# A change to a kernel

A Trainium2 kernel in raw Bass. Each change is traced through the code before it is run; then its result is given, and at the end why.

## The inputs

From the reference program:

~~~python
D_MODEL = 1024
BATCH = 1
SEQ = 512
DEPTH = 2
DEC_BATCH = 8
DEC_SEQ = 16
PAST_LEN = 256
CHUNK = 64
D_CONV = 512
N_CONV_HEADS = 8
CONV_WIDTH = 3
D_POOL = 512
POOL_WINDOWS = (2, 4, 8, 16)
N_POOL_GROUPS = len(POOL_WINDOWS)
POOL_GROUP = D_POOL // N_POOL_GROUPS
POOL_STATE = max(POOL_WINDOWS) - 1
D_MIX = D_CONV + D_POOL
D_IN = 3 * D_CONV + D_POOL
D_FF = 2816
N_MEM = 256
N_XHEADS = 4
XHEAD_DIM = D_MODEL // N_XHEADS
EPS = 1e-6
kernel_name = "hybrid_conv_pool_streaming_encoder_step"
_drawn_inputs = setup_inputs
def setup_inputs(seed: int = 0) -> dict:
    key = jax.random.key(seed)
    ks = jax.random.split(key, 24)
    nrm = lambda k, shape, s: jax.random.normal(k, shape, jnp.float32) * s
    return {
        "x_prompt": nrm(ks[0], (BATCH, SEQ, D_MODEL), 1.0),
        "x_sample": nrm(ks[1], (DEC_BATCH, DEC_SEQ, D_MODEL), 1.0),
        "mem_prompt": nrm(ks[2], (BATCH, N_MEM, D_MODEL), 1.0),
        "cache_mem_k": nrm(ks[3], (DEPTH, DEC_BATCH, N_MEM, N_XHEADS, XHEAD_DIM), 1.0),
        "cache_mem_v": nrm(ks[4], (DEPTH, DEC_BATCH, N_MEM, N_XHEADS, XHEAD_DIM), 1.0),
        "state_conv": nrm(ks[5], (DEPTH, DEC_BATCH, CONV_WIDTH - 1, D_CONV), 1.0),
        "state_pool": nrm(ks[6], (DEPTH, DEC_BATCH, POOL_STATE, D_POOL), 1.0),
        "ffn_norm": 1.0 + nrm(ks[7], (DEPTH, 2, D_MODEL), 0.05),
        "ffn_w_in": nrm(ks[8], (DEPTH, 2, D_MODEL, 2 * D_FF), D_MODEL ** -0.5),
        "ffn_w_out": nrm(ks[9], (DEPTH, 2, D_FF, D_MODEL), D_FF ** -0.5),
        "mix_norm": 1.0 + nrm(ks[10], (DEPTH, D_MODEL), 0.05),
        "mix_w_in": nrm(ks[11], (DEPTH, D_MODEL, D_IN), D_MODEL ** -0.5),
        "conv_w": nrm(ks[12], (DEPTH, CONV_WIDTH, D_CONV), CONV_WIDTH ** -0.5),
        "pool_w": nrm(ks[13], (DEPTH, N_POOL_GROUPS, POOL_GROUP, POOL_GROUP), POOL_GROUP ** -0.5),
        "pool_scale": 1.0 + nrm(ks[14], (DEPTH, D_POOL), 0.05),
        "mix_w_out": nrm(ks[15], (DEPTH, D_MIX, D_MODEL), D_MIX ** -0.5),
        "xattn_norm": 1.0 + nrm(ks[16], (DEPTH, D_MODEL), 0.05),
        "mem_norm": 1.0 + nrm(ks[17], (DEPTH, D_MODEL), 0.05),
        "xattn_wq": nrm(ks[18], (DEPTH, D_MODEL, D_MODEL), D_MODEL ** -0.5),
        "xattn_wkv": nrm(ks[19], (DEPTH, D_MODEL, 2 * D_MODEL), D_MODEL ** -0.5),
        "xattn_wo": nrm(ks[20], (DEPTH, D_MODEL, D_MODEL), D_MODEL ** -0.5),
        "final_norm": 1.0 + nrm(ks[21], (D_MODEL,), 0.05),
    }
def setup_inputs(seed=0):
    import zlib
    import numpy as np
    out = dict(_drawn_inputs(seed))
    spreads = {}
    factors = {'xattn_norm': 8.0}
    for name, (base, spread) in spreads.items():
        noise = np.random.default_rng([zlib.crc32(name.encode()), seed]).standard_normal(out[name].shape)
        drawn = base * np.exp(spread * noise) if base else spread * noise
        out[name] = __import__('jax').numpy.asarray(drawn.astype(out[name].dtype))
    for name, factor in factors.items():
        out[name] = (out[name] * factor).astype(out[name].dtype)
    return out
~~~

## The kernel

This version passes the check below. Parts that the changes do not touch are left out, as marked.

~~~python
import concourse.bass as bass
from concourse import mybir
from contextlib import ExitStack
D = 1024
P = 128
DEPTH = 2
TP, NB, TD = 512, 8, 16
T = TP + NB * TD
HT = T // 2
DC = 512
DFF = 2816
NMEM = 256
NH = 4
CW = 3
PS = 15
EPS = 1e-6
KC = D // P
# ... lines 18 to 21 left out
G_FFN, G_NEXT, G_MIX, G_ATT, G_MEM, G_PSCALE, G_CONV = (0, 8), 16, 24, 32, 40, 48, 52
# ... lines 23 to 39 left out
N_PRO = 8
# ... lines 41 to 49 left out
GROW_IN = dict(item_ready=4, item_done=4, w_hi=4, w_ready=4, raw_full0=16, raw_full1=16, gate_silu=2,
               hid_f32=2, hid_hi=2, hid_ready=2)
GROW_OUT = dict(item_ready=4, item_done=4, w_hi=4, w_ready=4, raw_full0=16, raw_full1=16)
GROW_BLOCKS = dict(w_ready=4, raw_full0=16, raw_full1=16)
GROW_PAIR = dict(k_turned=4, k_copied=4, scores_done=4, q_placed=1, nmax_dec=1, dec_exp=1, p_scaled=1, p_turned=1, p_placed=1,
                 raw_used=2, o_copied=1, o_turned=1, o_hi=1, o_placed=1, raw_full0=32, raw_full1=32, a_step=1,
                 v_step=5)
GROW_LAYER = dict(item_ready=N_LAYER, item_done=N_LAYER, w_hi=192, w_ready=192, raw_full0=56 * 16,
                  raw_full1=56 * 16, gate_silu=44, hid_f32=52, hid_hi=60, hid_ready=60, xn_hi=32, x_sq=32,
                  xn_ready=32, sq_added=28, recip_done=4, rstd_ready=4, par_ready=1, misc_loaded=48, pw_hi=1,
# ... lines 60 to 64 left out
class Counts:
    def __init__(self, eng, sems, settled, settles=False):
        self.settled = settled
        self.eng, self.sems, self.n, self.turns, self.last, self.settles = eng, sems, {}, [], None, settles
# ... lines 69 to 74 left out
    def take(self, name, n=1):
        self.n[name] = self.n.get(name, 0) + n
        self.eng.wait_ge(self.sems[name], self.value(name))
        if self.settles:
            self.settle()
    def settle(self):
        self.eng.sem_inc(self.settled, 1)
    def note(self, name, n=1):
        self.n[name] = self.n.get(name, 0) + n
    def did(self, name):
        self.note(name)
        self.last = name
    def own(self):
        if self.last:
            self.eng.wait_ge(self.sems[self.last], self.value(self.last))
    def loop(self, lo, hi, grow):
        return Turns(self, lo, hi, grow)
class Turns:
    def __init__(self, counts, lo, hi, grow):
        self.c, self.lo, self.hi, self.grow = counts, lo, hi, grow
    def __enter__(self):
        self.c.own()
        self.c.last = None
# ... lines 98 to 107 left out
    def __exit__(self, *error):
        if error[0]:
            return False
        self.c.own()
        self.c.last = None
# ... lines 113 to 118 left out
def program(nc, x_prompt, x_sample, mem_prompt, cache_k, cache_v, state_conv, state_pool, ffn_norm,
# ... lines 120 to 126 left out
    with ctx:
        def sb(name, shape, dt=f32):
            return ctx.enter_context(nc.sbuf_tensor(name, shape, dt))
        xT = sb("xT", [P, KC, T])
# ... lines 131 to 137 left out
        Mf = sb("Mf", [P, 7040])
# ... lines 139 to 143 left out
        ident = sb("ident", [P, P])
# ... lines 145 to 147 left out
        invc = sb("invc", [P, 16])
        small = sb("small", [P, 48])
        mem_rows = memT[:, :, :].rearrange("p k m -> p (k m)").rearrange("p (c d) -> p c d", c=2)
        gain_row = Mf[:, 5 * D:6 * D]
        psum = ctx.enter_context(nc.psum_tensor("psum", [P, 4096], f32))
        tmp = [Mf[:, i * T:(i + 1) * T] for i in range(4)]
        gate, val, sq = tmp[0:2], tmp[2:4], tmp[0:2]
        PX = PS + TP + NB * (PS + 16)
        UX = 2 + TP + NB * 18
        p_ext = [Mf[:, 2580 + i * 776:2580 + i * 776 + PX] for i in range(2)]
        u_ext = [Mf[:, 4132 + i * UX:4132 + (i + 1) * UX] for i in range(2)]
        sums = [Mf[:, 0:PX], Mf[:, 4132:4132 + PX]]
        pfx_pool = Mf[:, 5448:5928].rearrange("p (g b t) -> p g b t", g=4, t=PS)
        pfx_conv = Mf[:, 5928:5992].rearrange("p (g b t) -> p g b t", g=4, t=2)
        kv_st = [Mf[:, 2560 + i * 512:2560 + (i + 1) * 512].rearrange("p (c f) -> p c f", c=2) for i in range(4)]
        prob = [Mf[:, 4608 + i * 1024:4608 + (i + 1) * 1024].rearrange("p (t m) -> p t m", t=4) for i in range(2)]
        qblk, pblk = Mf[:, 0:2176], Mf[:, 2176:4352]
        k_dec = [Mf[:, 4352 + i * 1024:4352 + (i + 1) * 1024] for i in range(2)]
        p_dec, o_dec = Mf[:, 6400:6656], Mf[:, 6656:6912]
        KTp = Xflat[:, 0:4096].rearrange("p (a k m) -> p a k m", a=2, k=KC)
        memx = Xflat[:, 4096:8192].rearrange("p (a k m) -> p a k m", a=2, k=KC)
# ... lines 169 to 175 stand in the diff
            raw_used o_copied o_turned o_hi o_placed a_step v_step gain_loaded ms_made ms_read y_turned y_made y_sent""".split()
        S = {n: ctx.enter_context(nc.semaphore(n)) for n in names}
        def slot_of(n):
            return (n + N_PRO + (SHIFT if n >= I_ATT + A_WO else 0)) % 4
        def bank(s, b, lo=0, hi=512):
            return psum[:, (2 * s + b) * 512 + lo:(2 * s + b) * 512 + hi]
        def slot(s):
            return psum[:, s * 1024:(s + 1) * 1024]
        def tok(s):
            return slot(s).rearrange("p (b t) -> p b t", b=2)[:, :, 0:HT]
        def two(ap):
            return ap.rearrange("p (b t) -> p b t", b=2)
        def samples(ap, off, n):
            return ap[:, off:off + NB * n].rearrange("p (b t) -> p b t", b=NB)
        def diag(blk, c):
            return blk[:, c * 1024:c * 1024 + 1152].rearrange("p (e s) -> p e s", s=144)[:, :, 0:16]
        def raw_half(h):
            return raw[:, (h // 2) % 2, :].rearrange("p (k n) -> p k n", n=256)[:, :, (h % 2) * P:(h % 2 + 1) * P]
        def w_half(a, h):
            return W[:, a, h % 4, :].rearrange("p (k n) -> p k n", n=P)
        def done_value(l, n):
            return l * N_LAYER + (N_PRO + n + 1)
        def hidden(a, q):
            return H[:, a, q, :] if isinstance(q, int) else H[:, a, ds(q, 1), :].rearrange("p a t -> p (a t)")
        def dec_cols(a, c, n):
            return (a[:, :, TP + n * 32:TP + (n + 1) * 32] if isinstance(n, int) else a[:, :, ds(n * 32 + TP, 32)])\
                .rearrange("p (h c) (b t) -> p c b h t", c=2, b=2)[:, c]
        block = ctx.enter_context(nc.Block())
# ... lines 204 to 213 stand in the diff
                c.note(f"raw_full{u}", 16)
            def freed():
                c.take("w_ready", 2)
            def w_in(l, w, col):
                return ffn_w_in[ds(l, 1), w, :, ds(col, 256)]
            load(0, w_in(0, 0, 0))
            load(1, w_in(0, 0, DFF))
            def ffn_loads(l, w):
                for g, (k, g0) in enumerate(zip(GROUPS, GSTART)):
                    with c.loop(1 if w == 0 and g == 0 else 0, k // 2, GROW_BLOCKS) as i:
                        for u in range(2):
                            freed()
                            load(u, w_in(l, w, i * 256 + (g0 * P + u * DFF)))
                    with c.loop(0, 2, GROW_BLOCKS) as i:
                        for u in range(2):
                            freed()
# ... lines 230 to 235 left out
            def cached(cache, l, b, u):
                sp.dma_start(raw[:, u, :].rearrange("p (c d) -> p c d", c=2),
                             cache[ds(l, 1), ds(b, 1), :, :, :].rearrange("a b (c p) h d -> p (a b c) (h d)", p=P))\
                    .then_inc(S[f"raw_full{u}"], 16)
                c.note(f"raw_full{u}", 16)
# ... lines 241 to 262 left out
                        c.take("raw_used")
                        cached(cache_k, l, n * 2 + (4 + u), u)
                for u in range(2):
                    c.take("k_turned", 2)
                    cached(cache_v, l, 4 + u, u)
                for u in range(2):
                    c.take("raw_used")
                    cached(cache_v, l, 6 + u, u)
                for u in range(2):
                    c.take("raw_used")
                    load(u, wo[ds(l, 1), :, (2 + u) * 256:(3 + u) * 256])
                ffn_loads(l, 1)
                for u in range(2):
                    freed()
                    load(u, w_in(1 - l, 0, u * DFF))
        @block.gpsimd
# ... lines 279 to 290 stand in the diff
                    return (b % 4 + 1) * (rows + 16)
                pool.wait_ge(S["item_done"], done_value(l, n))
                c.settle()
                for b in range(NB):
                    pool.dma_start(s_out[ds(l, 1), b, :, col:col + 256].rearrange("a t f -> (a t) f"),
                                   stage[end(b) - rows:end(b), b // 4, :]).then_inc(S["stage_sent"], 16)
                pool.dma_start(p_out[ds(l, 1), :, :, col:col + 256].rearrange("a b t f -> (a b t) f"),
                               stage[16 - rows:16, 2, :]).then_inc(S["stage_sent"], 16)
                c.take("stage_sent", 16 * (NB + 1))
                pool.sem_inc(S["stage_free"], 1)
            with c.loop(0, DEPTH, GROW_LAYER) as l:
                for j in range(2):
                    sent(l, I_MIX + M_SP[j], pool_s_out, pool_p_out, j * 256, PS)
                for j in range(2):
                    sent(l, I_MIX + M_SC[j], conv_s_out, conv_p_out, j * 256, 2)
                pool.wait_ge(S["hid_ready"], l * GROW_LAYER["hid_ready"] + HID_Q)
                c.settle()
                nc.gpsimd.memset(qblk, 0.0).then_inc(S["dec_zeroed"], 1)
                for items, out, i0 in ((A_KB, mem_k_out, 0), (A_VB, mem_v_out, 2)):
                    for h in range(NH):
                        pool.wait_ge(S["item_done"], done_value(l, I_ATT + items[h]))
                        c.settle()
                        pool.dma_start(out[ds(l, 1), 0, :, h, :].rearrange("a (c p) d -> p (a c) d", p=P),
                                       kv_st[i0 + h % 2]).then_inc(S["kv_sent"], 16)
                        c.take("kv_sent", 16)
                        pool.sem_inc(S["k_sent"], 1)
                nc.gpsimd.memset(pblk, 0.0).then_inc(S["dec_zeroed"], 1)
            pool.wait_ge(S["item_done"], done_value(DEPTH - 1, I_FFN[1]))
            pool.dma_start(gain_row, final_norm.partition_broadcast(P)).then_inc(S["gain_loaded"], 16)
        @block.scalar
        def _(act):
            c = Counts(act, S, S["settled_act"])
            def split(h):
                if h % 2 == 0:
                    c.take(f"raw_full{(h // 2) % 2}", 16)
# ... lines 326 to 340 stand in the diff
                c.take("recip_done")
                c.own()
                nc.scalar.activation(rstd[:, :], sqsum[:, :], ACT.Sqrt).then_inc(S["rstd_ready"], 1)
                c.did("rstd_ready")
            def hidden_hi(out, v):
                c.take("hid_f32")
                c.own()
                nc.scalar.activation(out, v, ACT.Copy).then_inc(S["hid_hi"], 1)
# ... lines 349 to 354 stand in the diff
                nc.scalar.activation(Mf[:, 5 * D:6 * D], mem_rows[:, i, :], ACT.Square,
                                     accum_out=small[:, i:i + 1]).then_inc(S["mem_sq"], 1)
                c.did("mem_sq")
            act.wait_ge(S["mem_ms"], 1)
            c.own()
# ... lines 360 to 373 stand in the diff
                    if first and e == 0:
                        rms()
                    c.take("item_done")
                    c.own()
                    nc.scalar.activation(gate[e], gate[e], ACT.Silu).then_inc(S["gate_silu"], 1)
                    c.did("gate_silu")
                    split(h0 + 4 + e)
                for e in range(2):
                    c.take("item_ready")
                    c.note("item_done")
                    hidden_hi(hidden(0, q(e)), val[e])
                    split(h0 + 6 + e)
            def update(m, h, gcol=None):
                c.take("item_ready")
                c.take("item_done")
                if gcol is not None:
                    norm_part(m, gcol)
                split(h + 4)
# ... lines 392 to 409 left out
            with c.loop(0, DEPTH, GROW_LAYER) as l:
                c.own()
                act.dma_start(mrow[:, 0, :].rearrange("p (g d) -> p g d", g=4),
                              pool_w[ds(l, 1)].rearrange("a g c d -> c (a g) d")).then_inc(S["misc_loaded"], 16)
                act.dma_start(mrow[0:NB * PS, 1, :], state_pool[ds(l, 1)].rearrange("a b t f -> (a b t) f"))\
                    .then_inc(S["misc_loaded"], 16)
                act.dma_start(mrow[0:NB * 2, 2, :], state_conv[ds(l, 1)].rearrange("a b t f -> (a b t) f"))\
                    .then_inc(S["misc_loaded"], 16)
                c.take("par_ready")
                ffn(0)
                c.take("misc_loaded", 48)
                c.own()
                nc.scalar.activation(pw[:, 0, :, :], mrow[:, 0, :].rearrange("p (g f) -> p g f", g=4), ACT.Copy)\
                    .then_inc(S["pw_hi"], 1)
                c.did("pw_hi")
                c.take("item_ready")
                c.note("item_done")
                h = H_MIX
                for kind, e in MIX_STEPS:
# ... lines 429 to 432 left out
                    if kind == "W":
                        c.own()
                        nc.scalar.activation(two(H[:, 0, 4 + e, :]), tok(slot_of(n)), ACT.Copy,
                                             scale=parl[:, G_PSCALE + e:G_PSCALE + e + 1]).then_inc(S["part_hi"], 1)
                        c.did("part_hi")
                    c.note("item_done")
# ... lines 439 to 442 left out
                    if kind in "PCVB":
                        split(h + 4)
# ... lines 445 to 447 left out
                for m in range(KC):
# ... lines 449 to 452 left out
                    c.own()
                    nc.scalar.activation(H[:, 0, m, :], val[m % 2], ACT.Copy).then_inc(S["hid_hi"], 1)
                    c.did("hid_hi")
                    split(H_Q + 4 + m)
                for k in range(KC):
                    c.own()
                    nc.scalar.activation(memx[:, 0, k, :], memT[:, k, :], ACT.Copy,
                                         scale=parl[:, G_MEM + k:G_MEM + k + 1]).then_inc(S["part_hi"], 1)
                    c.did("part_hi")
                def part_hi(out, in_):
                    c.own()
                    nc.scalar.activation(out, in_, ACT.Copy).then_inc(S["part_hi"], 1)
                    c.did("part_hi")
                h = H_KV
                for kind, e in ATT_STEPS:
                    if kind == "s":
                        continue
# ... lines 470 to 474 left out
                    if kind == "V":
                        part_hi(Vp[0][:, :, e * 256:(e + 1) * 256], two(slot(s))[:, :, 0:256])
                    if kind == "S":
                        c.take("nmax_ready")
                        for t in range(4):
                            c.own()
                            last = "exp_done" if t == 3 else "a_step"
                            o = 4 + 16 * (e % 2)
                            nc.scalar.activation(prob[e % 2][:, t, :], slot(s)[:, t * 256:(t + 1) * 256], ACT.Exp,
                                                 bias=small[:, o + t:o + t + 1], scale=1.0 / 16,
                                                 accum_out=small[:, o + 4 + t:o + 5 + t]).then_inc(S[last], 1)
                            c.did(last)
                    if kind == "T":
                        part_hi(PT[:, 0, :, :], two(slot(s)))
                    if kind == "O":
                        part_hi(H[:, 0, 2 * e:2 * e + 2, 0:TP], two(slot(s)))
                    c.note("item_done")
                    if kind in "KV":
                        split(h + 4)
                        split(h + 5)
                        h += 2
                c.take("dec_zeroed", 2)
                def copy_keys(first, halves):
                    for j in halves:
# ... lines 499 to 501 left out
                        c.own()
                        nc.scalar.activation(k_dec[j % 2], slot(j % 2), ACT.Copy).then_inc(S["k_copied"], 1)
                        c.did("k_copied")
                def exps():
                    c.take("nmax_dec")
                    c.own()
                    nc.scalar.activation(p_dec, bank(2, 0, 0, 256), ACT.Exp, bias=small[:, 40:41], scale=1.0 / 16,
                                         accum_out=small[:, 41:42]).then_inc(S["dec_exp"], 1)
                    c.did("dec_exp")
                def output_hi(n):
                    c.take("o_turned")
                    for i in range(2):
                        c.own()
                        last = "o_hi" if i else "a_step"
                        nc.scalar.activation(dec_cols(H[:, 0], i, n),
                                             bank(3, 0, i * P, (i + 1) * P).rearrange("p (b h t) -> p b h t", b=2, h=4),
                                             ACT.Copy).then_inc(S[last], 1)
                        c.did(last)
# ... lines 520 to 526 left out
                c.note("scores_done", 2)
                c.note("raw_full0", 8 * 16)
                c.note("raw_full1", 8 * 16)
                for m in range(KC):
                    update(m, H_WO + m, G_FFN[1])
                ffn(1)
            act.wait_ge(S["ms_read"], 2)
            c.own()
            nc.scalar.activation(small[:, 0:5], small[:, 0:5], ACT.Sqrt).then_inc(S["rstd_ready"], 1)
            for t in range(5):
                act.wait_ge(S["y_made"], t + 1)
                dst = y_prompt[0, t * P:(t + 1) * P, :] if t < 4 else y_sample.rearrange("b t d -> (b t) d")
                act.dma_start(dst, Mf[:, t * D:(t + 1) * D]).then_inc(S["y_sent"], 16)
            act.wait_ge(S["y_sent"], 80)
        @block.vector
        def _(dve):
            c = Counts(dve, S, S["settled_dve"])
            TT = nc.vector.tensor_tensor
            def step(name="v_step"):
                c.own()
                c.did(name)
                return S[name]
            def split(h):
# ... lines 550 to 566 stand in the diff
                s = step("recip_done")
                nc.vector.reciprocal(sqsum[:, :], sqsum[:, :]).then_inc(s, 1)
            def scaled(out, n):
                s = step("item_done")
                TT(two(out), tok(slot_of(n)), two(rstd[:, :]), ALU.mult).then_inc(s, 1)
            def hidden_lo(chunk, v):
# ... lines 573 to 608 stand in the diff
                rms(n)
                c.take("rstd_ready")
            def gate_up(q, n, h0, first):
                for e in range(2):
                    if first and e == 0:
                        first_item(n - 1)
                    else:
                        c.take("item_ready")
                    scaled(gate[e], n + e)
                    split(h0 + 4 + e)
                for e in range(2):
                    c.take("item_ready")
                    scaled(val[e], n + 2 + e)
                    c.take("gate_silu")
                    s = step("hid_f32")
                    TT(val[e], val[e], gate[e], ALU.mult).then_inc(s, 1)
                    hidden_lo(q(e), val[e])
                    split(h0 + 6 + e)
            def update(m, n, h, scale, gcol=None):
                c.take("item_ready")
                s = step("item_done")
                x = xT[:, m, :].rearrange("p a (b t) -> p (a b) t", b=2) if not isinstance(m, int) else two(xT[:, m, :])
                nc.vector.scalar_tensor_tensor(out=x, in0=tok(slot_of(n)), scalar=scale, in1=x, op0=ALU.mult,
                                               op1=ALU.add).then_inc(s, 1)
                if gcol is not None:
                    lo_part(m, gcol)
                split(h + 4)
# ... lines 636 to 654 left out
            with c.loop(0, DEPTH, GROW_LAYER) as l:
# ... lines 656 to 672 left out
                nc.vector.tensor_copy(Mf[:, 5448:5928], bank(slot_of(I), 0, 0, 480)).then_inc(s, 1)
                s = step("item_done")
                nc.vector.tensor_copy(Mf[:, 5928:5992], bank(slot_of(I), 1, 0, 64)).then_inc(s, 1)
# ... lines 676 to 680 left out
                def pooled(e):
                    w = 2 << e
                    p, n = p_ext[e % 2], I + M_P[e]
                    prefixed(p, e, pfx_pool, PS)
# ... lines 685 to 687 left out
                    TT(p[:, PS:PS + HT], bank(s_, 0, 0, HT), r[:, 0:HT], ALU.mult).then_inc(s, 1)
                    s = step()
                    TT(p[:, PS + HT:PS + TP], bank(s_, 1, 0, TP - HT), r[:, HT:TP], ALU.mult).then_inc(s, 1)
                    s = step("item_done")
                    TT(samples(p, PS + TP, PS + 16)[:, :, PS:], samples(bank(s_, 1), TP - HT, 16),
                       samples(r, TP, 16), ALU.mult).then_inc(s, 1)
# ... lines 694 to 701 left out
                    o = PS - (w - 1)
                    s = step()
                    nc.vector.scalar_tensor_tensor(
                        out=samples(v, TP, 16), in0=samples(src, PS + TP, PS + 16)[:, :, o:o + 16],
                        scalar=1.0 / w, in1=samples(p, PS + TP, PS + 16)[:, :, PS:],
                        op0=ALU.mult, op1=ALU.subtract).then_inc(s, 1)
                    s = step()
                    nc.vector.scalar_tensor_tensor(out=v[:, w - 1:TP], in0=src[:, PS:PS + TP - w + 1],
                                                   scalar=1.0 / w, in1=p[:, PS + w - 1:PS + TP],
                                                   op0=ALU.mult, op1=ALU.subtract).then_inc(s, 1)
                    s = step()
                    TT(v[:, 0:w - 1], src[:, o:o + w - 1], invc[:, 0:w - 1], ALU.mult).then_inc(s, 1)
                    s = step("hid_f32")
                    TT(v[:, 0:w - 1], v[:, 0:w - 1], p[:, PS:PS + w - 1], ALU.subtract).then_inc(s, 1)
# ... lines 716 to 724 left out
                def conv(e):
# ... lines 726 to 729 left out
                    TT(u[:, 2:2 + TP], val[e % 2][:, 0:TP], gate[e % 2][:, 0:TP], ALU.mult).then_inc(s, 1)
                    s = step("v_step")
                    TT(samples(u, 2 + TP, 18)[:, :, 2:], samples(val[e % 2], TP, 16), samples(gate[e % 2], TP, 16),
                       ALU.mult).then_inc(s, 1)
                    t = p_ext[e % 2][:, 0:UX - 2]
                    for k in range(CW):
                        col = parl[:, G_CONV + 4 * k + e:G_CONV + 4 * k + e + 1]
                        s = step()
                        if k == 0:
                            nc.vector.tensor_scalar(t, u[:, 0:UX - 2], col, None, ALU.mult).then_inc(s, 1)
                        else:
                            nc.vector.scalar_tensor_tensor(out=t, in0=u[:, k:k + UX - 2], scalar=col, in1=t,
                                                           op0=ALU.mult, op1=ALU.add).then_inc(s, 1)
                def gated(e):
# ... lines 744 to 746 left out
                    TT(v[:, 0:TP], v[:, 0:TP], t[:, 0:TP], ALU.mult).then_inc(s, 1)
                    s = step("hid_f32")
                    TT(samples(v, TP, 16), samples(v, TP, 16), samples(t, 2 + TP, 18)[:, :, 0:16],
                       ALU.mult).then_inc(s, 1)
                    hidden_lo(e, v)
                h = H_MIX
                for kind, e in MIX_STEPS:
# ... lines 754 to 761 left out
                    elif kind == "p":
                        state_rows(I + M_SP[e], PS)
# ... lines 764 to 771 left out
                    elif kind == "W":
                        c.take("part_hi")
                        s = step("item_done")
                        nc.vector.scalar_tensor_tensor(out=two(H[:, 1, 4 + e, :]), in0=tok(slot_of(I + M_PW[e])),
                                                       scalar=parl[:, G_PSCALE + e:G_PSCALE + e + 1],
                                                       in1=two(Hf[:, 0, 4 + e, :]), op0=ALU.mult,
                                                       op1=ALU.subtract).then_inc(s, 1)
                    if kind in "PCVB":
                        split(h + 4)
# ... lines 781 to 789 left out
                for m in range(KC):
# ... lines 791 to 796 left out
                    split(H_Q + 4 + m)
                for k in range(KC):
                    c.take("part_hi")
                    s = step("memx_ready")
                    nc.vector.scalar_tensor_tensor(out=memx[:, 1, k, :], in0=memT[:, k, :],
                                                   scalar=parl[:, G_MEM + k:G_MEM + k + 1],
                                                   in1=memx[:, 0, k, :].bitcast(f32), op0=ALU.mult,
                                                   op1=ALU.subtract).then_inc(s, 1)
                h = H_KV
                for kind, e in ATT_STEPS:
                    if kind == "s":
                        o = 4 + 16 * (e % 2)
                        for t in range(4):
                            s = step("prob_ready" if t == 3 else "v_step")
                            nc.vector.tensor_scalar(prob[e % 2][:, t, :], prob[e % 2][:, t, :],
                                                    small[:, o + 8 + t:o + 9 + t], None, ALU.mult).then_inc(s, 1)
                        continue
# ... lines 814 to 818 left out
                    if kind == "K":
# ... lines 820 to 822 left out
                        nc.vector.tensor_copy(kv_st[e % 2], two(slot(s_))[:, :, 0:256]).then_inc(s, 1)
# ... lines 824 to 828 left out
                    elif kind == "V":
# ... lines 830 to 833 left out
                        nc.vector.tensor_copy(kv_st[2 + e % 2], two(slot(s_))[:, :, 0:256]).then_inc(s, 1)
                        s = step("item_done")
                        TT(Vp[1][:, :, e * 256:(e + 1) * 256], two(slot(s_))[:, :, 0:256],
                           Vp[0][:, :, e * 256:(e + 1) * 256].bitcast(f32), ALU.subtract).then_inc(s, 1)
                    elif kind == "S":
                        o = 4 + 16 * (e % 2)
                        s = step()
                        nc.vector.tensor_reduce(small[:, o + 12:o + 16], slot(s_).rearrange("p (t m) -> p t m", t=4),
                                                axis=AX.X, op=ALU.max).then_inc(s, 1)
                        s = step("nmax_ready")
                        nc.vector.tensor_scalar(small[:, o:o + 4], small[:, o + 12:o + 16], -1.0 / 16, None,
                                                ALU.mult).then_inc(s, 1)
                        c.take("exp_done")
                        s = step("item_done")
                        nc.vector.reciprocal(small[:, o + 8:o + 12], small[:, o + 4:o + 8]).then_inc(s, 1)
                    elif kind == "T":
                        c.take("part_hi")
                        s = step("item_done")
                        TT(PT[:, 1, :, :], two(slot(s_)), PT[:, 0, :, :].bitcast(f32), ALU.subtract).then_inc(s, 1)
                    elif kind == "O":
                        c.take("part_hi")
                        s = step("item_done")
                        TT(H[:, 1, 2 * e:2 * e + 2, 0:TP], two(slot(s_)), Hf[:, 0, 2 * e:2 * e + 2, 0:TP],
                           ALU.subtract).then_inc(s, 1)
                    if kind in "KV":
                        split(h + 4)
                        split(h + 5)
                        h += 2
                c.note("k_sent", 2)
                c.take("dec_zeroed")
                def maxima():
                    c.take("scores_done", 4)
                    s = step()
                    nc.vector.tensor_reduce(small[:, 43:44], bank(2, 0, 0, 256), axis=AX.X, op=ALU.max).then_inc(s, 1)
                    s = step("nmax_dec")
                    nc.vector.tensor_scalar(small[:, 40:41], small[:, 43:44], -1.0 / 16, None, ALU.mult)\
                        .then_inc(s, 1)
                def probabilities():
                    c.take("dec_exp")
                    s = step()
                    nc.vector.reciprocal(small[:, 42:43], small[:, 41:42]).then_inc(s, 1)
                    s = step("p_scaled")
                    nc.vector.tensor_scalar(p_dec, p_dec, small[:, 42:43], None, ALU.mult).then_inc(s, 1)
# ... lines 877 to 906 left out
                for m in range(KC):
                    update(m, I + A_WO + m, H_WO + m, 1.0, G_FFN[1])
# ... lines 909 to 911 left out
            nc.vector.tensor_scalar(small[:, 0:5], bank(3, 0, 0, 5), EPS, None, ALU.add).then_inc(s, 1)
            s = step("ms_read")
            nc.vector.reciprocal(small[:, 0:5], small[:, 0:5]).then_inc(s, 1)
            c.take("rstd_ready")
            dve.wait_ge(S["gain_loaded"], 16)
            for t in range(5):
                dve.wait_ge(S["y_turned"], t + 1)
                s = step("y_made")
                nc.vector.scalar_tensor_tensor(out=Mf[:, t * D:(t + 1) * D], in0=slot(t % 4),
                                               scalar=small[:, t:t + 1], in1=gain_row, op0=ALU.mult,
                                               op1=ALU.mult).then_inc(s, 1)
        @block.tensor
        def _(pe):
# ... lines 925 to 932 left out
            def token_item(n, h, moving, K=KC, ready=None):
                c.take("item_done")
                c.take("w_ready")
# ... lines 936 to 942 left out
                last.then_inc(S["item_ready"], 1)
                c.note("item_ready")
            def norm_item(n):
                c.take("sq_added", 7)
                norm_sum(slot_of(n))
            def norm_sum(s):
                for b in range(2):
                    last = mm(bank(s, b, 0, HT), onesd[:, :], sqsum[:, b * HT:(b + 1) * HT], start=True, stop=True)
                last.then_inc(S["item_ready"], 1)
                c.note("item_ready")
            def turn(out, in_, k=P):
                return nc.tensor.transpose(out, in_, ident[0:k, 0:k])
            def chunk_ready(name):
                at = {}
                def ready(k):
# ... lines 958 to 978 stand in the diff
                c.take("item_done", 1)
                xn = chunk_ready("xn_ready")
                token_item(n + 1, h, X[:, :, :, :], ready=xn)
                c.note("xn_ready", KC)
                norm_item(n)
            def four(n, h, moving, K=KC, ready=None):
                for m in range(4):
                    token_item(n + m, h + m, moving, K, ready if m == 0 else None)
            def ffn(w):
                h = (H_FFN0, H_FFN1)[w]
                for g, k in enumerate(GROUPS):
                    n, it = I_FFN[w] + FFN_IN[g], k // 2
                    if g == 0:
                        stage_first(n - 1, h)
                        for m in range(1, 4):
# ... lines 994 to 1002 left out
                    c.note("hid_ready", k)
                    h += KC
            with c.loop(0, DEPTH, GROW_LAYER) as l:
                ffn(0)
                I, h = I_MIX, H_MIX
                c.take("misc_loaded", 48)
                c.take("item_done")
                s = slot_of(I)
                for g in range(4):
                    turn(bank(s, 0, g * 120, (g + 1) * 120), mrow[0:120, 1, g * P:(g + 1) * P], 120)
                for g in range(4):
                    last = turn(bank(s, 1, g * 16, (g + 1) * 16), mrow[0:16, 2, g * P:(g + 1) * P], 16)
                last.then_inc(S["item_ready"], 1)
                c.note("item_ready")
                def state_item(n, ext, n0, after):
# ... lines 1018 to 1021 left out
                    for j in range(2):
                        for i in range(2):
                            turn(bank(s, 0, i * 256 + j * P, i * 256 + (j + 1) * P)[0:r],
                                 ext[j][:, n0 + TP + i * r:n0 + TP + (i + 1) * r])
                        last = turn(bank(s, 1, j * P, (j + 1) * P)[0:16, :], ext[j][:, n0 + TP - 16:n0 + TP])
                    last.then_inc(S["item_ready"], 1)
                    c.note("item_ready")
                for kind, e in MIX_STEPS:
# ... lines 1030 to 1035 left out
                    elif kind == "p":
                        state_item(I + M_SP[e], p_ext, PS, ("item_done", done_value(l, I + M_P[2 * e + 1])))
                    elif kind == "c":
                        state_item(I + M_SC[e], u_ext, 2, ("item_done", done_value(l, I + M_B[2 * e])))
                    elif kind == "W":
# ... lines 1041 to 1047 left out
                        c.note("item_ready")
# ... lines 1049 to 1055 left out
                c.note("hid_ready", 4)
# ... lines 1057 to 1062 left out
                def kv_item(n, h, ready=None):
                    c.take("item_done")
                    c.take("w_ready", 2)
# ... lines 1066 to 1074 left out
                    c.note("item_ready")
                h = H_KV
                for kind, e in ATT_STEPS:
                    if kind == "s":
                        continue
                    if kind in "KV":
                        kv_item(I + (A_KB if kind == "K" else A_VB)[e], h, mem_chunk if (kind, e) == ("K", 0) else None)
                        if (kind, e) == ("K", 0):
                            c.note("memx_ready", KC)
                        h += 2
                        continue
                    c.take("item_done")
                    s = slot_of(I + dict(k=A_TK, S=A_S, T=A_TP, O=A_PV)[kind][e])
                    if kind == "k":
                        pe.wait_ge(S["item_done"], done_value(l, I + A_KB[e]))
                        for i in range(2):
                            for m in range(2):
                                last = turn(bank(s, 0, i * 256 + m * P, i * 256 + (m + 1) * P),
                                            kv_st[e % 2][:, m, i * P:(i + 1) * P])
                    elif kind == "S":
# ... lines 1095 to 1097 left out
                        for t in range(4):
                            for i in range(2):
                                last = three_passes([slot(s)[:, t * 256:(t + 1) * 256]], i, 2,
                                                    lambda a, o: H[:, a, 2 * e + i, t * P:(t + 1) * P],
                                                    lambda a, o: KTp[:, a, 2 * e + i, :])
                    elif kind == "T":
                        c.take("prob_ready")
                        for t in range(4):
                            for m in range(2):
                                last = turn(bank(s, m, t * P, (t + 1) * P), prob[e % 2][:, t, m * P:(m + 1) * P])
# ... lines 1108 to 1115 left out
                    c.note("item_ready")
                pe.wait_ge(S["item_done"], done_value(l, I + A_PV[3]))
                def turn_keys(j):
                    if j % 2 == 0:
                        c.take(f"raw_full{j // 2}", 16)
                    for k in range(4):
                        for m in range(2):
                            f = (j % 2) * 4 + k
                            last = turn(slot(j % 2)[:, k * 256 + m * P:k * 256 + (m + 1) * P],
                                        raw[:, j // 2, m * D + f * P:m * D + (f + 1) * P])
                    last.then_inc(S["k_turned"], 1)
                    c.note("k_turned")
                def score(j):
# ... lines 1129 to 1136 left out
                    c.note("scores_done")
                def turn_probabilities():
                    c.take("p_scaled")
                    for m in range(2):
                        last = turn(bank(2, 1, m * P, (m + 1) * P), p_dec[:, m * P:(m + 1) * P])
                    last.then_inc(S["p_turned"], 1)
                    c.note("p_turned")
                def output():
                    c.take("p_placed")
                    for b in range(2):
                        c.take(f"raw_full{b}", 16)
                        for hd in range(NH):
                            e = b * NH + hd
                            for m in range(2):
                                last = mm(bank(3, 1, 0, 256), pblk[:, m * 1024 + e * P:m * 1024 + (e + 1) * P],
                                          raw[:, b, m * D + hd * 256:m * D + (hd + 1) * 256],
                                          start=(e == 0 and m == 0), stop=(e == 7 and m == 1))
                        last.then_inc(S["raw_used"], 1)
                        c.note("raw_used")
                def turn_output():
                    c.take("o_copied")
                    for i in range(2):
                        last = turn(bank(3, 0, i * P, (i + 1) * P), o_dec[:, i * P:(i + 1) * P])
                    last.then_inc(S["o_turned"], 1)
                    c.note("o_turned")
                c.n["raw_full0"] = c.n["raw_full1"] = 30 * 16
# ... lines 1163 to 1188 left out
                c.note("dec_exp")
                c.take("o_placed", 4)
                c.n["raw_full0"] = c.n["raw_full1"] = 56 * 16
# ... lines 1192 to 1195 left out
            for t in range(5):
# ... lines 1197 to 1205 left out
                for k in range(KC):
                    last = turn(slot(t % 4)[:, k * P:(k + 1) * P], xT[:, k, t * P:(t + 1) * P])
# ... lines 1208 to 1215 left out
INPUTS = ["x_prompt", "x_sample", "mem_prompt", "cache_mem_k", "cache_mem_v", "state_conv", "state_pool", "ffn_norm",
          "ffn_w_in", "ffn_w_out", "mix_norm", "mix_w_in", "conv_w", "pool_w", "pool_scale", "mix_w_out",
          "xattn_norm", "mem_norm", "xattn_wq", "xattn_wkv", "xattn_wo", "final_norm"]
OUTPUTS = [(1, TP, D), (NB, 16, D), (DEPTH, 1, NMEM, NH, 256), (DEPTH, 1, NMEM, NH, 256), (DEPTH, 1, 2, DC),
           (DEPTH, 1, PS, DC), (DEPTH, NB, 2, DC), (DEPTH, NB, PS, DC)]
# ... lines 1221 to 1235 left out
~~~

## The check

Each version is built for the chip and then run in the instruction-level simulator with its race detector on. The run must end, and the outputs must be finite and agree with the reference within bounds. A version can fail by a data race, a semaphore race, a deadlock, NaN or inf, wrong values, a read of memory that it has not written, or a refusal by the build. The simulator fills memory that was never written with NaN and refuses most reads of bytes that still belong to an earlier tile.

## Change 1, to the kernel above

~~~diff
--- before.py
+++ after.py
@@ -169,7 +169,7 @@
         PT = Xflat[:, 6144:8192].rearrange("p (a c t) -> p a c t", a=2, c=2)
         Vp = [Xflat[:, 8192:10240].rearrange("p (c f) -> p c f", c=2), Mr[:, :].rearrange("p (c f) -> p c f", c=2)]
         pw = Mr[:, 0:1024].rearrange("p (a g f) -> p a g f", a=2, g=4)
-        names = """x_loaded0 x_loaded1 x_loaded2 x_loaded3 x_loaded4 mem_loaded rows_loaded misc_loaded consts raw_full0 raw_full1 w_hi w_ready item_ready
+        names = """x_loaded0 x_loaded1 x_loaded2 x_loaded3 x_loaded4 x_copied counts_made mem_loaded rows_loaded misc_loaded consts raw_full0 raw_full1 w_hi w_ready item_ready
             item_done mem_sq mem_ms mem_rstd xn_hi x_sq xn_ready sq_added recip_done rstd_ready gate_silu hid_f32
             hid_hi hid_ready par_ready pw_hi pw_ready part_hi memx_ready exp_done prob_ready nmax_ready nmax_dec mem_scaled settled_sp settled_pool settled_act settled_dve settled_pe stage_free stage_sent
             kv_sent k_sent dec_zeroed k_turned k_copied scores_done q_placed dec_exp p_scaled p_turned p_placed
@@ -204,10 +204,11 @@
         @block.sync
         def _(sp):
             c = Counts(sp, S, S["settled_sp"], True)
-            sp.dma_start(mem_rows, mem_prompt[0].rearrange("(c p) d -> p c d", p=P)).then_inc(S["mem_loaded"], 16)
             for t in range(5):
                 src = x_prompt[0, t * P:(t + 1) * P, :] if t < 4 else x_sample.rearrange("b t d -> (b t) d")
                 sp.dma_start(Mf[:, t * D:(t + 1) * D], src).then_inc(S[f"x_loaded{t}"], 16)
+            sp.wait_ge(S["x_loaded2"], 16)
+            sp.dma_start(mem_rows, mem_prompt[0].rearrange("(c p) d -> p c d", p=P)).then_inc(S["mem_loaded"], 16)
             def load(u, ap, k=KC):
                 sp.dma_start(raw[:, u, 0:k * 256].rearrange("p (k n) -> p k n", n=256),
                              ap.rearrange("a (k p) n -> p (a k) n", p=P)).then_inc(S[f"raw_full{u}"], 16)
@@ -279,12 +280,16 @@
         def _(pool):
             c = Counts(pool, S, S["settled_pool"], True)
             nc.gpsimd.memset(ident[:, :], 0.0).then_inc(S["consts"], 1)
+            pool.wait_ge(S["consts"], 1)
+            nc.gpsimd.affine_select(out=ident[:, :], in_=ident[:, :], compare_op=ALU.not_equal, fill=1.0,
+                                    base=0, pattern=[[-1, P]], channel_multiplier=1).then_inc(S["consts"], 1)
             nc.gpsimd.memset(onesd[:, :], 1.0 / D).then_inc(S["consts"], 1)
             for t in range(PS):
-                nc.gpsimd.memset(invc[:, t:t + 1], 1.0 / (t + 1)).then_inc(S["consts"], 1)
-            pool.wait_ge(S["consts"], 2 + PS)
-            nc.gpsimd.affine_select(out=ident[:, :], in_=ident[:, :], compare_op=ALU.not_equal, fill=1.0,
-                                    base=0, pattern=[[-1, P]], channel_multiplier=1).then_inc(S["consts"], 1)
+                nc.gpsimd.memset(invc[:, t:t + 1], 1.0 / (t + 1)).then_inc(S["counts_made"], 1)
+            pool.wait_ge(S["mem_rstd"], 1)
+            for i in range(2):
+                nc.gpsimd.tensor_scalar(mem_rows[:, i, :], mem_rows[:, i, :], small[:, 2 + i:3 + i], None,
+                                        ALU.mult).then_inc(S["mem_scaled"], 1)
             pool.sem_inc(S["stage_free"], 1)
             def sent(l, n, s_out, p_out, col, rows):
                 def end(b):
@@ -326,15 +331,19 @@
                 c.own()
                 nc.scalar.activation(w_half(0, h), raw_half(h), ACT.Copy).then_inc(S["w_hi"], 1)
                 c.did("w_hi")
-            def norm_part(m, gcol):
+            def hi_part(m, gcol):
                 c.own()
                 nc.scalar.activation(X[:, 0, m, :], xT[:, m, :], ACT.Copy, scale=parl[:, gcol + m:gcol + m + 1])\
                     .then_inc(S["xn_hi"], 1)
                 c.did("xn_hi")
+            def square(m):
                 c.own()
                 nc.scalar.activation(sqsum[:, :] if m == 0 else sq[m % 2], xT[:, m, :], ACT.Square)\
                     .then_inc(S["x_sq"], 1)
                 c.did("x_sq")
+            def norm_part(m, gcol):
+                hi_part(m, gcol)
+                square(m)
             def rms():
                 c.take("item_ready")
                 c.note("item_done")
@@ -349,6 +358,12 @@
                 c.did("hid_hi")
             for r0, src in parameter_rows(ffn_norm, mix_norm, xattn_norm, mem_norm, pool_scale, conv_w, final_norm):
                 act.dma_start(mrow[r0:r0 + src.shape[0], 0, 0:P], src).then_inc(S["rows_loaded"], 16)
+            for t in (1, 3):
+                act.wait_ge(S["item_ready"], t + 2)
+                c.own()
+                nc.scalar.activation(xT[:, :, t * P:(t + 1) * P], slot((t + 1) % 4).rearrange("p (k t) -> p k t", k=KC),
+                                     ACT.Copy).then_inc(S["x_copied"], 1)
+                c.did("x_copied")
             act.wait_ge(S["mem_loaded"], 16)
             for i in range(2):
                 c.own()
@@ -360,14 +375,19 @@
             nc.scalar.activation(small[:, 2:4], small[:, 2:4], ACT.Sqrt).then_inc(S["mem_rstd"], 1)
             c.did("mem_rstd")
             c.note("item_ready", N_PRO)
-            c.take("item_done", N_PRO)
+            c.take("item_done", 6)
+            c.note("item_done", 2)
             c.take("par_ready")
+            for m in range(KC):
+                hi_part(m, G_FFN[0])
+                if m % 4 == 1:
+                    split(m // 4)
+            split(2)
+            split(3)
             for m in range(KC):
                 if m >= 3:
                     act.wait_ge(S["sq_added"], m - 2)
-                norm_part(m, G_FFN[0])
-                if m % 2 == 0:
-                    split(m // 2)
+                square(m)
             def gate_up(q, h0, first):
                 for e in range(2):
                     c.take("item_ready")
@@ -550,17 +570,21 @@
                 c.take("w_hi")
                 s = step("w_ready")
                 TT(w_half(1, h), raw_half(h), w_half(0, h).bitcast(f32), ALU.subtract).then_inc(s, 1)
-            def lo_part(m, gcol):
+            def lo_only(m, gcol):
                 c.take("xn_hi")
                 s = step("xn_ready")
                 nc.vector.scalar_tensor_tensor(out=X[:, 1, m, :], in0=xT[:, m, :],
                                                scalar=parl[:, gcol + m:gcol + m + 1],
                                                in1=X[:, 0, m, :].bitcast(f32), op0=ALU.mult,
                                                op1=ALU.subtract).then_inc(s, 1)
+            def add_square(m):
                 c.take("x_sq")
                 if m:
                     s = step("sq_added")
                     TT(sqsum[:, :], sqsum[:, :], sq[m % 2], ALU.add).then_inc(s, 1)
+            def lo_part(m, gcol):
+                lo_only(m, gcol)
+                add_square(m)
             def rms(n):
                 s = step("item_done")
                 nc.vector.tensor_scalar(two(sqsum[:, :]), tok(slot_of(n)), EPS, None, ALU.add).then_inc(s, 1)
@@ -573,36 +597,41 @@
                 c.take("hid_hi")
                 s = step("hid_ready")
                 TT(hidden(1, chunk), v, hidden(0, chunk).bitcast(f32), ALU.subtract).then_inc(s, 1)
-            dve.wait_ge(S["consts"], 3 + PS)
             dve.wait_ge(S["item_ready"], 1)
             s = step("item_done")
             nc.vector.tensor_copy(par[:, :], bank(0, 0, 0, N_PAR)).then_inc(s, 1)
             s = step("par_ready")
             nc.vector.tensor_copy(parl[:, 0:KC], par[:, 0:KC]).then_inc(s, 1)
+            for t in range(5):
+                if t % 2:
+                    continue
+                dve.wait_ge(S["item_ready"], t + 2)
+                s = step("item_done")
+                nc.vector.tensor_copy(xT[:, :, t * P:(t + 1) * P],
+                                      slot((t + 1) % 4).rearrange("p (k t) -> p k t", k=KC)).then_inc(s, 1)
+            dve.wait_ge(S["x_copied"], 2)
+            c.own()
+            dve.sem_inc(S["item_done"], 2)
+            c.note("item_done", 2)
             dve.wait_ge(S["mem_sq"], 2)
             s = step("v_step")
             nc.vector.tensor_scalar(small[:, 2:4], small[:, 0:2], 1.0 / D, EPS, ALU.mult, ALU.add).then_inc(s, 1)
             s = step("mem_ms")
             nc.vector.reciprocal(small[:, 2:4], small[:, 2:4]).then_inc(s, 1)
-            dve.wait_ge(S["mem_rstd"], 1)
-            for i in range(2):
-                s = step("mem_scaled")
-                nc.vector.tensor_scalar(mem_rows[:, i, :], mem_rows[:, i, :], small[:, 2 + i:3 + i], None,
-                                        ALU.mult).then_inc(s, 1)
-            dve.wait_ge(S["item_ready"], 3)
+            for m in range(KC):
+                lo_only(m, G_FFN[0])
+                if m % 4 == 1:
+                    split(m // 4)
+            dve.wait_ge(S["item_ready"], N_PRO)
             for i in range(2):
                 s = step("item_done")
                 nc.vector.tensor_copy(memT[:, :, i * P:(i + 1) * P],
-                                      slot(1 + i).rearrange("p (k t) -> p k t", k=KC)).then_inc(s, 1)
-            for t in range(5):
-                dve.wait_ge(S["item_ready"], t + 4)
-                s = step("item_done")
-                nc.vector.tensor_copy(xT[:, :, t * P:(t + 1) * P],
-                                      slot((t + 3) % 4).rearrange("p (k t) -> p k t", k=KC)).then_inc(s, 1)
+                                      slot(2 + i).rearrange("p (k t) -> p k t", k=KC)).then_inc(s, 1)
+            split(2)
+            split(3)
             for m in range(KC):
-                lo_part(m, G_FFN[0])
-                if m % 2 == 0:
-                    split(m // 2)
+                add_square(m)
+            dve.wait_ge(S["counts_made"], PS)
             c.n["item_ready"] = N_PRO
             def first_item(n):
                 c.take("item_ready", 2)
@@ -958,21 +987,23 @@
                     at.setdefault(k, c.value(name, k + 1))
                     pe.wait_ge(S[name], at[k])
                 return ready
-            pe.wait_ge(S["consts"], 3 + PS)
+            pe.wait_ge(S["consts"], 3)
             pe.wait_ge(S["rows_loaded"], 16 * PARAM_LOADS)
             turn(bank(0, 0, 0, N_PAR), mrow[0:N_PAR, 0, 0:P], N_PAR).then_inc(S["item_ready"], 1)
+            for t in range(5):
+                pe.wait_ge(S[f"x_loaded{t}"], 16)
+                if t >= 3:
+                    pe.wait_ge(S["item_done"], t - 2)
+                for k in range(KC):
+                    last = turn(slot((t + 1) % 4)[:, k * P:(k + 1) * P], Mf[:, t * D + k * P:t * D + (k + 1) * P])
+                last.then_inc(S["item_ready"], 1)
             pe.wait_ge(S["mem_scaled"], 2)
             for i in range(2):
+                pe.wait_ge(S[("x_copied", "item_done")[i]], (1, 3)[i])
                 for k in range(KC):
-                    last = turn(slot(1 + i)[:, k * P:(k + 1) * P], mem_rows[:, i, k * P:(k + 1) * P])
+                    last = turn(slot(2 + i)[:, k * P:(k + 1) * P], mem_rows[:, i, k * P:(k + 1) * P])
                 last.then_inc(S["item_ready"], 1)
-            for t in range(5):
-                pe.wait_ge(S[f"x_loaded{t}"], 16)
-                if t:
-                    pe.wait_ge(S["item_done"], t)
-                for k in range(KC):
-                    last = turn(slot((t + 3) % 4)[:, k * P:(k + 1) * P], Mf[:, t * D + k * P:t * D + (k + 1) * P])
-                last.then_inc(S["item_ready"], 1)
+            pe.wait_ge(S["item_done"], N_PRO - 4)
             c.note("item_ready", N_PRO)
             c.note("item_done", N_PRO - 4)
             def stage_first(n, h):
~~~

### Trace

1. The diff, in order.
   - Names: adds `x_copied` and `counts_made`.
   - SP: five x loads go first, then a wait on `x_loaded2`, then the `mem_rows` load.
   - Pool: `affine_select` moves behind `ident`'s memset. `invc` memsets count on `counts_made`. Pool now scales `mem_rows` and raises `mem_scaled`.
   - ACT helper: `norm_part` becomes `hi_part` plus `square`.
   - ACT prologue: copies x tiles 1 and 3 to `xT`. `item_done` is taken as 6 plus a note of 2. All hi parts come first, then squares, with splits 0 to 3 moved.
   - DVE: `lo_part` is split likewise. It copies x tiles 0, 2 and 4, adds 2 to `item_done` by `sem_inc`, and does `memT` after the lo parts.
   - PE: parameters, then x into slots 1,2,3,0,1, then mem into slots 2,3.

2. Constants. Can `consts >= 3` pass with a constant unwritten? Three Pool instructions increment it: `ident` memset, `affine_select`, `onesd` memset. Three needs all of them. `pool.wait_ge(S["consts"], 1)` stands before the other two are issued, so only the memset meets it. DVE lost its wait of `3 + PS`. Its printed use of these constants is `invc` in `pooled`, and `dve.wait_ge(S["counts_made"], PS)` needs all 15 increments before the layer loop.

3. PE's PSUM slots, by hand. `item_ready`: parameters 1 (slot 0), x0 2 (slot 1), x1 3 (slot 2), x2 4 (slot 3), x3 5 (slot 0), x4 6 (slot 1), mem0 7 (slot 2), mem1 8 (slot 3).
   DVE's `item_done`: par 1, x0 2, x2 3, x4 4, then `sem_inc` to 6, memT 7 and 8.
   - x3 reuses slot 0 after `item_done >= 1`: par copied.
   - x4 reuses slot 1 after 2: x0 copied.
   - mem0 reuses slot 2 after `x_copied >= 1`: ACT's x1 copy.
   - mem1 reuses slot 3 after `item_done >= 3`: x2 copied.
   Each refill waits on the very reader of that slot. Slots are 1024 floats, two whole banks, so different slots share no bank.

4. Readers' thresholds. ACT waits `t + 2`, giving 3 and 5 for t = 1, 3, and reads slots 2 and 0. DVE waits 2, 4, 6 and reads slots 1, 3, 1. Both match step 3. ACT and DVE may read PSUM together, but in different banks. Their `xT` columns are disjoint.

5. Does the bulk increment lie about items 5 and 6? Before `dve.sem_inc(S["item_done"], 2)` stand `dve.wait_ge(S["x_copied"], 2)` and `c.own()`, which waits `item_done >= 4`. The Trainium skill's PSUM page warns that a sequencer increment does not wait for engine completion; here both waits precede it, so x0 to x4 are all in `xT`. `c.note("item_done", 2)` sets the DVE count at 6, so the next `own` is consistent and memT gives 7, 8.

6. PE after the prologue: it waits 4, notes 4, and `stage_first` takes 5, then `token_item` takes 6. With `slot_of`, the first items use slots 0 and 1, last used by x3 and x4. Values 5 and 6 both arrive only after x3 and x4 are copied. The following items take 7 and 8 for slots 2 and 3, which are memT copies 0 and 1. The new order keeps this alignment.

7. `mem_rows` aliases `memT`. Could a transposed write overtake a read? The chain is: DMA `mem_loaded`; ACT squares, `mem_sq` 2; DVE `mem_ms`; ACT `mem_rstd`; Pool scaling; `mem_scaled` 2; PE turns; `item_ready` 8; DVE `dve.wait_ge(S["item_ready"], N_PRO)`; memT writes. Every turn has ended before either memT write. Pool's two scalings touch disjoint rows and need no wait between them across its cores. Their operands are SBUF only, so the GpSimd rule on PSUM is kept, and `small[:, 2 + i:3 + i]` is a per-partition scalar written before `mem_rstd`.

8. `Mf` staging. x rows occupy columns 0 to 5119. ACT's mem squares write 5120 to 6143, clear of them. `sq` is columns 0 to 1279, where x0 and x1 were staged. `square` runs after `item_done >= 6`, which implies all five x items were turned. No overwrite of a pending read.

9. ACT's new order. `hi_part` for m = 0 to 7 reads `xT` after `item_done >= 6`, and `parl` after `par_ready`. DVE's `lo_only` follows `xn_hi` and its own `x_copied` wait, so it sees ACT's tiles too. Squares: m=0 to `sqsum`, m=1 to `sq[1]`, m=2 to `sq[0]`. m=3 waits `sq_added >= 1`, the add of m=1. m=7 waits 5, the add of m=5. Totals remain 8 `xn_hi`, 8 `x_sq`, 7 `sq_added`.

10. Splits. Both engines run split 0 after m=1, split 1 after m=5, then 2 and 3 before the squares or adds. ACT's even ones take `raw_full0` at h=0 and `raw_full1` at h=2. These are the two initial SP loads. Four splits on each side equals the old four at m = 0, 2, 4, 6. Writes go to `W` halves 0 to 3, not used yet.

11. Could the new waits form a cycle? ACT's x copies need PE x3, which needs `item_done` 1. PE x4 needs 2. DVE then needs `x_copied` 2 and issues `mem_ms`; ACT issues `mem_rstd`, then takes 6, already reached. Pool follows `mem_rstd`. PE mem turns follow Pool. DVE's lo parts need only ACT's hi parts, and then `item_ready` 8. ACT's square m=3 waits for DVE, which waits for mem turns and split 2, 3. ACT issued those splits before its squares, and mem turns need nothing of the squares. PE's first product needs `item_done` 6, `w_ready` and `xn_ready`; the norm item needs 7 adds. SP's wait on `x_loaded2` needs only its own DMA. No cycle. `stage_free` comes later on Pool, after `mem_rstd`, which the chain reaches.

12. ACT notes items 7 and 8 without waiting. Does it read `memT` too soon? Its next read is the `memx` loop in the layer, after `ffn(0)` has taken far higher `item_done` values. The order is inherited from those takes. Pool's read of `small` is likewise ahead of the final `small[:, 0:5]` write through `mem_scaled`, PE and DVE.

13. Values. ACT Copy of fp32 PSUM into fp32 `xT` is a plain copy, and ScalarE computes in FP32 per the Trainium skill's ScalarE page. The mem scaling has the same operands as before, moved to another engine. Two more semaphores are small against the 256 on the core, of which some are reserved.

14. Weighing: no fault appeared. The riskiest access is the reuse of slots 0 and 1 by the first layer items, while ACT rather than DVE emptied slot 0; `dve.wait_ge(S["x_copied"], 2)` before the `sem_inc` closes it. The alias of `mem_rows` and `memT` is closed by the wait for `N_PRO`. What remains is the unseen handling in `Counts.value` and `Turns`, whose incoming counts are unchanged. The forecast is a pass.

Verdict before the run: it passes the check (chance of passing: 88 in 100).

### Result

The version passed the check.

## Why change 1 passed

A near version failed with a semaphore race:

~~~text
SemaphoreRace: DVE (I-3787) increments semaphore 116:item_done from 2 to 3 and is not ordered after PE (I-7236)'s wait for it >= 2, which can be met by DVE (I-3785) (incremented it to 2) and also by this update: on hardware the wait may pass after either.
~~~

From that version to this one:

~~~diff
--- before.py
+++ after.py
@@ -208,4 +208,5 @@
                 src = x_prompt[0, t * P:(t + 1) * P, :] if t < 4 else x_sample.rearrange("b t d -> (b t) d")
                 sp.dma_start(Mf[:, t * D:(t + 1) * D], src).then_inc(S[f"x_loaded{t}"], 16)
+            sp.wait_ge(S["x_loaded2"], 16)
             sp.dma_start(mem_rows, mem_prompt[0].rearrange("(c p) d -> p c d", p=P)).then_inc(S["mem_loaded"], 16)
             def load(u, ap, k=KC):
@@ -604,7 +605,4 @@
             for t in range(5):
                 if t % 2:
-                    dve.wait_ge(S["x_copied"], t // 2 + 1)
-                    dve.sem_inc(S["item_done"], 1)
-                    c.note("item_done")
                     continue
                 dve.wait_ge(S["item_ready"], t + 2)
@@ -612,4 +610,8 @@
                 nc.vector.tensor_copy(xT[:, :, t * P:(t + 1) * P],
                                       slot((t + 1) % 4).rearrange("p (k t) -> p k t", k=KC)).then_inc(s, 1)
+            dve.wait_ge(S["x_copied"], 2)
+            c.own()
+            dve.sem_inc(S["item_done"], 2)
+            c.note("item_done", 2)
             dve.wait_ge(S["mem_sq"], 2)
             s = step("v_step")
@@ -997,9 +999,10 @@
                 last.then_inc(S["item_ready"], 1)
             pe.wait_ge(S["mem_scaled"], 2)
-            pe.wait_ge(S["item_done"], 4)
             for i in range(2):
+                pe.wait_ge(S[("x_copied", "item_done")[i]], (1, 3)[i])
                 for k in range(KC):
                     last = turn(slot(2 + i)[:, k * P:(k + 1) * P], mem_rows[:, i, k * P:(k + 1) * P])
                 last.then_inc(S["item_ready"], 1)
+            pe.wait_ge(S["item_done"], N_PRO - 4)
             c.note("item_ready", N_PRO)
             c.note("item_done", N_PRO - 4)
~~~

The place easiest to break is DVE's standalone `dve.sem_inc(S["item_done"], 2)`, made on a semaphore that DVE's own copies also raise. Before it stand `dve.wait_ge(S["x_copied"], 2)` and `c.own()`. The latter waits for `item_done` >= 4, so the increments of the parameter copy (1), x0 (2), x2 (3) and x4 (4) have all landed. The jump from 4 to 6 cannot be what first meets PE's waits for 1, 2, 3 or 4.

The near version put `dve.sem_inc(S["item_done"], 1)` in the loop at t = 1, after `dve.wait_ge(S["x_copied"], t // 2 + 1)` only. That orders it after ACT's copy of x1, but not after DVE's x0 copy, whose increment makes 2. The message says that PE's wait for 2 "can be met by" either; from the counts this is likely the `t - 2` wait at t = 4, which guards slot 1 against x4 being turned in before x0 is copied out.

The rule that an increment which could meet a wait in place of one that the wait counted must be ordered after that wait, or after the increments that it counted, is behind the message. The Trainium skill's PSUM page gives the reason why the `sem_inc` by itself is not ordered after DVE's copy: sequencer instructions do not wait for earlier engine work to complete.

On a chip. No chip run of this version is shown, and a pass in the simulator leaves that open.

The trace in hindsight. The forecast was right. Step 5 decided it: it quotes the `sem_inc`, names `c.own()` as a wait for 4, and cites the sequencer warning. It asks only about values 5 and 6, however, and does not test PE's waits for 2 and 3; the wait for 2 is the one that the message reports broken in the near version. Step 14 then credits `dve.wait_ge(S["x_copied"], 2)` alone; a wait on `x_copied` stood in the near version too, and `c.own()` is what that one lacked.

A false claim, in step 11: "DVE's lo parts need only ACT's hi parts". That loop also runs `split(m // 4)` at m = 1 and 5, which takes `w_hi`; no cycle follows.

Step 6's slots for the first layer items rest on left-out index constants. The pass settles the doubt about `Counts.value` and `Turns` for this simulator run.

To carry over. When an engine's sequencer raises by `sem_inc` a semaphore that its own compute instructions also raise, check that it first waits for those instructions' increments or makes an explicit drain, or is ordered after the waits that count them. A wait on another engine's semaphore need not order them, and a lower threshold waited on elsewhere that counts increments which the `sem_inc` is not ordered after can be at stake unless that wait is ordered before the `sem_inc`.
